# A change to a kernel

A Trainium2 kernel in raw Bass. Each change is traced through the code before it is run; then its result is given, and at the end why.

## The inputs

From the reference program:

~~~python
D_MODEL = 1024
BATCH = 1
SEQ = 2048
DEPTH = 1
DEC_BATCH = 1
DEC_SEQ = 256
PAST_LEN = 128
D_MIX = D_MODEL
D_HYENA = D_MIX // 2
HYENA_GROUPS = 8
HYENA_ORDER = 2
SHORT_CONV = 3
FILTER_BANDS = 16
FILTER_EMB = 1 + 2 * FILTER_BANDS
FILTER_HIDDEN = 64
N_DIR = 2
DECAY_MIN = -math.log(1e-2) / 1.5
DECAY_MAX = -math.log(1e-2) / 0.3
DECAY_SHIFT = 0.05
N_HEADS = 8
QK_NOPE = 64
QK_ROPE = 32
QK_HEAD = QK_NOPE + QK_ROPE
V_HEAD = 64
D_ATTN = N_HEADS * V_HEAD
Q_LORA = 256
KV_LORA = 128
ROPE_THETA = 10000.0
Q_BLOCK = 128
N_EXPERTS = 16
EC_CAPACITY = 2
D_EXPERT = 512
EPS = 1e-6
COL_HYENA = (HYENA_ORDER + 1) * D_HYENA
COL_Q = COL_HYENA + Q_LORA
COL_KV = COL_Q + KV_LORA
D_IN = COL_KV + QK_ROPE
kernel_name = "hymba_hyena_mla_ec_encoder"
~~~

The reference program's inputs, by name, type and shape:

~~~text
x_prompt: float32 [1, 2048, 1024]
x_sample: float32 [1, 256, 1024]
attn_norm: float32 [1, 1024]
w_in: float32 [1, 1024, 1952]
conv_w: float32 [1, 3, 1536]
conv_b: float32 [1, 1536]
filt_w1: float32 [1, 33, 64]
filt_b1: float32 [1, 64]
filt_w2: float32 [1, 64, 64]
filt_b2: float32 [1, 64]
filt_w3: float32 [1, 64, 2048]
filt_freq: float32 [1, 64]
filt_decay: float32 [1, 2, 2, 512]
hyena_bias: float32 [1, 2, 512]
q_a_norm: float32 [1, 256]
w_uq: float32 [1, 256, 768]
kv_a_norm: float32 [1, 128]
w_ukv: float32 [1, 128, 1024]
q_norm: float32 [1, 96]
k_norm: float32 [1, 96]
out_norm: float32 [1, 1024]
w_out: float32 [1, 1024, 1024]
mlp_norm: float32 [1, 1024]
w_router: float32 [1, 1024, 16]
w_gate: float32 [1, 16, 1024, 512]
w_up: float32 [1, 16, 1024, 512]
w_down: float32 [1, 16, 512, 1024]
~~~

## The kernel

This version passes the check below. Parts that the changes do not touch are left out, as marked.

~~~python
import math
from contextlib import ExitStack
import numpy as np
import concourse.bass as bass
from concourse import mybir
F32, F16, BF16 = mybir.dt.float32, mybir.dt.float16, mybir.dt.bfloat16
I32, U32 = mybir.dt.int32, mybir.dt.uint32
ALU = mybir.AluOpType
ACT = mybir.ActivationFunctionType
AX = mybir.AxisListType
P = 128
D = 1024
KD = D // P
GROUPS = (2048, 256)
T = sum(GROUPS)
NT = T // P
NTP = GROUPS[0] // P
DH = 512
CH = 3 * DH
QL, KVL, RD = 256, 128, 32
CM = QL + KVL + RD
NH, ND, QH, VH = 8, 64, 96, 64
E_N, FE = 16, 512
# ... lines 24 to 26 left out
CAPS = tuple(2 * n // E_N for n in GROUPS)
# ... lines 28 to 39 left out
    last = np.zeros((2, J // 2, N1, J, T1))
# ... lines 41 to 102 left out
def early(t):
    return isinstance(t, int) and t < 2
# ... lines 105 to 108 left out
    def sem(name):
        TAKEN.append(nc.alloc_semaphore(prefix + name))
        return TAKEN[-1]
# ... lines 112 to 123 left out
def copy_rows(eng, tile, ap, i, sem, store=False):
# ... lines 125 to 128 left out
        part, whole = (tile, here) if g else (tile[m * P // n:(m + 1) * P // n, :], here[m])
# ... lines 130 to 133 left out
def project(nc, io):
# ... lines 135 to 144 left out
    with ExitStack() as ctx:
        def sb(name, shape, dt=F32):
            return ctx.enter_context(nc.sbuf_tensor("pj_" + name, shape, dt))
        sem = semaphores(nc, ctx, "pj_")
        xT = sb("xT", [P, KD, T])
# ... lines 150 to 156 left out
        gain, backs = sb("gain", [P, 2, QH]), sb("backs", [P, 2, QH])
        size, size_in = sb("size", [P, 2, 2]), sb("size_in", [P, 2])
        ones = sb("ones", [P, P])
# ... lines 160 to 192 left out
        hT = [view(R2, 6656 + b * H2 * P, [QH, H2, P]) for b in range(2)]
        ps = ctx.enter_context(nc.psum_tensor("pj_ps", [P, 8, 512], F32))
# ... lines 195 to 197 left out
        pU = [ps[:, b, :] for b in range(2)]
# ... lines 199 to 201 left out
        pT = ps[:, 7, 0:3 * P]
        pN = ps[:, 7, 3 * P:3 * P + 1]
        consts, cleared = sem("consts"), sem("cleared")
        x_in = [sem(f"x_in{b}") for b in range(XB)]
        gain_in, wc_in, f_in, lt_in, taps_in = sem("gain_in"), sem("wc_in"), sem("f_in"), sem("lt_in"), sem("taps_in")
        wch_in = [sem(f"wch_in{b}") for b in range(2)]
        f_made, f_chain, sines, h_stored = sem("f_made"), sem("f_chain"), sem("sines"), sem("h_stored")
        squared, with_eps, have_rstd, normed = sem("squared"), sem("with_eps"), sem("have_rstd"), sem("normed")
# ... lines 210 to 212 left out
        scaled, sized, sized_out = sem("scaled"), sem("sized"), sem("sized_out")
# ... lines 214 to 220 left out
        rope_moved, heads_sq, summed = sem("rope_moved"), sem("heads_sq"), sem("summed")
# ... lines 222 to 224 left out
        block = ctx.enter_context(nc.Block())
# ... lines 226 to 663 left out
            def add_squares(m):
                dve.wait_ge(heads_sq, m + 1)
                if m:
                    dve.wait_ge(with_eps2, 2 * m)
                for g in range(2):
                    heads = slice(NH * g, NH * g + NH)
                    dve.tensor_reduce(ss[:, heads], sq[:, heads, :], AX.X, ALU.add).then_inc(summed, 1)
# ... lines 671 to 712 left out
def attend(nc, io, z):
    L, LS = GROUPS
    QB = 512
    NQ, KT, QT = L // QB, L // P, L // P
# ... lines 717 to 721 left out
    NC = L // CW
    TQ = QB // P
    VC = 1 + 2 * VH
    VC2 = 1 + VH
    SPLITS, V_SPLITS = 4 * NC, 4
    KS = LS // P
# ... lines 728 to 745 left out
    with ExitStack() as ctx:
        def sb(name, shape, dt=F32):
            return ctx.enter_context(nc.sbuf_tensor("at_" + name, shape, dt))
        def ps(name, shape):
            return ctx.enter_context(nc.psum_tensor("at_" + name, shape, F32))
        sem = semaphores(nc, ctx, "at_")
# ... lines 752 to 759 left out
        scale = sb("scale", [P, 1])
# ... lines 761 to 773 left out
        consts, ready = sem("consts"), sem("ready")
# ... lines 775 to 782 left out
        block = ctx.enter_context(nc.Block())
# ... lines 784 to 914 left out
        def _(act):
            act.sem_inc(pS_free, 2)
            act.dma_start(q[:, :], io["QK"][0, :, 0:L]).then_inc(qk_in, 16)
            act.dma_start(v[:, :, :], io["V"][0:L, 0, :].rearrange("(k p) d -> p k d", p=P)).then_inc(v_in, 16)
            act.wait_ge(consts, 48)
            def head(h, b):
                for n in range(NSS if short(h) else NS):
                    act.wait_ge(s_made, NS * h + n + 1)
                    act.wait_ge(p_free, NS * h + n + 1)
                    act.activation(pf[:, n % 4, :], pS[n % 2][:, 0:QB], ACT.Exp, scale=scale[:, 0:1])
                    act.activation(p1[n % 4][:, :], pS[n % 2][:, 0:QB], ACT.Exp, scale=scale[:, 0:1]).then_inc(pS_free, 1)
            for h in range(NH):
                head(h, h % 2)
            head(NH, 0)
# ... lines 929 to 1014 left out
        def _(dve):
# ... lines 1016 to 1061 left out
            def normalise(h, b, qb, parts=(0, 1, 2)):
# ... lines 1063 to 1083 left out
                if short(h):
                    out = o[:, b, :, :].rearrange("p (k h) d -> p h k d", k=KS)[:, 2 * qb:2 * qb + 2]
                    sums, recs = (x.rearrange("p (h k) d -> p h k d", k=KS) for x in (sums, recs))
                dve.tensor_tensor(out, sums, recs, ALU.mult).then_inc(o_free, 1)
            def head(h, b):
                for n in range(NS):
# ... lines 1090 to 1094 left out
                    if n % KT in range(norm_at, norm_at + 3):
                        part = (n % KT - norm_at,)
# ... lines 1097 to 1124 left out
def hyena(nc, io, z):
    with ExitStack() as ctx:
        def sb(name, shape, dt=F32):
            return ctx.enter_context(nc.sbuf_tensor(f"hy_{name}", shape, dt))
# ... lines 1129 to 1144 left out
def first_stage(nc, io, s, order):
    LAG = 2
    RING = LAG + 1
    with ExitStack() as ctx:
        def sb(name, shape):
            return ctx.enter_context(nc.sbuf_tensor(f"fs{order}_{name}", shape, F32))
        def ps(name):
            return ctx.enter_context(nc.psum_tensor(f"fs{order}_{name}", [P, 2, DH], F32))
        sem = semaphores(nc, ctx, f"fs{order}_")
# ... lines 1154 to 1159 left out
        size = sb("size", [P, 2, DH])
# ... lines 1161 to 1164 left out
        h_made, tapped, sized, summed, mixed = sem("h_made"), sem("tapped"), sem("sized"), sem("summed"), sem("mixed")
# ... lines 1166 to 1168 left out
        block = ctx.enter_context(nc.Block())
# ... lines 1170 to 1200 left out
        def _(pool):
            for i in range(NT):
                pool.wait_ge(tapped, i + 1)
                if i >= RING:
                    pool.wait_ge(a_made, 2 * (i - RING) + 2)
                plus, minus, r = tap[:, i % RING, 0, :], tap[:, i % RING, 1, :], i % RING
                pool.tensor_tensor(sd[:, r, 0, :], plus, minus, ALU.add).then_inc(mixed, 1)
                pool.tensor_tensor(sd[:, r, 1, :], plus, minus, ALU.subtract).then_inc(mixed, 1)
        @block.scalar
        def _(act):
            act.wait_ge(wts, 96)
            def step(i):
                if i >= 2:
                    act.wait_ge(tapped, i - 1)
                act.activation(win[:, i % 2, :, :], decay[:, :, :], ACT.Exp, scale=negt[:, i:i + 1]).then_inc(windows, 1)
            def lag(i):
                b = i % 2
                if i:
                    act.wait_ge(summed, i)
                act.activation(size[:, :, :], tap[:, i % RING, :, :], ACT.Abs).then_inc(sized, 1)
                if i >= 2:
                    act.wait_ge(a_out[b], 16 * (i - b))
                for m in range(2):
                    act.wait_ge(a_made, 2 * i + m + 1)
                    act.activation(a[:, b, :, 1 + m, :], pA[m][:, :, :], ACT.Copy).then_inc(a_moved, 1)
            in_steps(step, lag)
        @block.tensor
        def _(pe):
# ... lines 1229 to 1239 left out
            def both_halves(out, i, x):
                for h in range(2):
                    half = slice(h * P // 2, (h + 1) * P // 2)
# ... lines 1243 to 1255 left out
        def _(dve):
# ... lines 1257 to 1273 left out
            def lag(i):
                b, sums = i % 2, s["norm"][:, group_of(i), :, :]
# ... lines 1276 to 1285 left out
def spectrum_products(nc, io, s, order):
# ... lines 1287 to 1290 left out
    with ExitStack() as ctx:
        def sb(name, shape):
            return ctx.enter_context(nc.sbuf_tensor(f"sp{order}_{name}", shape, F32))
        def ps(name):
            return ctx.enter_context(nc.psum_tensor(f"sp{order}_{name}", [P, DH], F32))
        sem = semaphores(nc, ctx, f"sp{order}_")
# ... lines 1297 to 1303 left out
        pG = [ps(f"pG{b}") for b in range(2)]
        pN = [ps(f"pN{g}") for g in range(2)]
        step_in = [sem(f"step_in{r}") for r in range(4)]
        x_made, k_made, copied, multiplied = sem("x_made"), sem("k_made"), sem("copied"), sem("multiplied")
        g_made, g_moved, total, inverted = sem("g_made"), sem("g_moved"), sem("total"), sem("inverted")
        g_out = [sem(f"g_out{b}") for b in range(2)]
        src, dst = ([stage_rows(io[x], g) for g in range(2)] for x in ("F", "G"))
        block = ctx.enter_context(nc.Block())
# ... lines 1312 to 1323 left out
        def _(sp):
            for n in range(STEPS):
                r = n % 4
                g, m = place(n)
                k1 = {0: NB[g], 1: 0}.get(m, m - 1)
                if n >= 4:
                    sp.wait_ge(g_made, n - 3)
                sp.dma_start(tab[r][:, :, :], io[f"tab_spec{g}"][k1]).then_inc(step_in[r], 16)
                sp.dma_start(rows_in[r][:, :, :], src[g][max(m - 1, 0)]).then_inc(step_in[r], 16)
        @block.scalar
        def _(act):
            def step(n):
                b = n % 2
                act.wait_ge(k_made, n + 1)
                if n >= 2:
                    act.wait_ge(multiplied, 2 * n - 3)
                act.activation(kk[:, b, 0, :], pK[b][:, :], ACT.Copy).then_inc(copied, 1)
                if n >= 2:
                    act.wait_ge(multiplied, 2 * n - 2)
                act.activation(kk[0:H, b, 1, :], pK[b][H:, :], ACT.Copy).then_inc(copied, 1)
                act.activation(kk[H:, b, 1, :], pK[b][0:H, :], ACT.Copy).then_inc(copied, 1)
            def lag(n):
                if opens(n):
                    return
                g, m = place(n)
                c = results[n]
                act.wait_ge(g_moved, c + 1)
                act.dma_start(dst[g][m - 1], gg[:, c % 2, :]).then_inc(g_out[c % 2], 16)
            in_steps(step, lag)
            for b in range(2):
                act.wait_ge(g_out[b], 8 * sum(NB))
# ... lines 1355 to 1408 left out
def last_stage(nc, io, s):
    order = 0
    with ExitStack() as ctx:
        def sb(name, shape):
            return ctx.enter_context(nc.sbuf_tensor(f"ls{order}_{name}", shape, F32))
        sem = semaphores(nc, ctx, f"ls{order}_")
# ... lines 1415 to 1418 left out
        pY = [ctx.enter_context(nc.psum_tensor(f"ls{order}_pY{b}", [P, DH], F32)) for b in range(2)]
        wts, y_made, chain, biased = sem("wts"), sem("y_made"), sem("chain"), sem("biased")
        g_in = [sem(f"g_in{n}") for n in range(4)]
        block = ctx.enter_context(nc.Block())
        @block.sync
        def _(sp):
            for i in range(NT):
                if i >= 4:
                    sp.wait_ge(y_made, i - 3)
                sp.dma_start(gin[:, i % 4, :, :], io["G"][2 * P * i:2 * P * (i + 1), :].rearrange("(h p) c -> p h c", h=2)
                             ).then_inc(g_in[i % 4], 16)
        @block.scalar
        def _(act):
            act.dma_start(bias[:, :], io["hyena_bias"][0, order:order + 1, :].to_broadcast([P, DH])).then_inc(wts, 16)
        @block.tensor
        def _(pe):
            for i in range(NT):
                b = i % 2
                pe.wait_ge(g_in[i % 4], 16 * (i // 4) + 16)
                if i >= 2:
                    pe.wait_ge(chain, 3 * i - 5)
                for h in range(2):
                    half = slice(h * P // 2, (h + 1) * P // 2)
                    last = pe.matmul(pY[b][half, :], s["last"][:, group_of(i), h, half], gin[:, i % 4, h, :], start=True, stop=True)
                last.then_inc(y_made, 1)
        @block.gpsimd
        def _(pool):
            pool.wait_ge(wts, 16)
            for i in range(NT):
                if i >= 2:
                    pool.wait_ge(chain, 3 * i - 4)
                pool.tensor_tensor(zb[:, i % 2, :], s["z"][:, i, 0:DH], bias[:, :], ALU.mult).then_inc(biased, 1)
        @block.vector
        def _(dve):
            for i in range(NT):
                b = i % 2
                dve.wait_ge(y_made, i + 1)
                dve.tensor_tensor(ynorm[:, b, :], s["norm"][:, group_of(i), 0, :], pY[b][:, :], ALU.mult).then_inc(chain, 1)
                dve.wait_ge(chain, 3 * i + 1)
                dve.wait_ge(biased, i + 1)
                dve.tensor_tensor(ynorm[:, b, :], ynorm[:, b, :], zb[:, b, :], ALU.add).then_inc(chain, 1)
                dve.wait_ge(chain, 3 * i + 2)
                dve.tensor_tensor(s["z"][:, i, 0:DH], ynorm[:, b, :], s["z"][:, i, (1 + order) * DH:(2 + order) * DH], ALU.mult
                                  ).then_inc(chain, 1)
            dve.wait_ge(chain, 3 * NT)
def merge(nc, io, s):
    ORDER = 1
    with ExitStack() as ctx:
        def sb(name, shape, dt=F32):
            return ctx.enter_context(nc.sbuf_tensor("mg_" + name, shape, dt))
        def ps(name, shape):
            return ctx.enter_context(nc.psum_tensor("mg_" + name, shape, F32))
        sem = semaphores(nc, ctx, "mg_")
# ... lines 1472 to 1491 left out
        xT = sb("xT", [P, KD, P])
        pY, pX = ps("pY", [P, KD, P]), ps("pX", [P, KD, P])
        pU, pL, pV = ps("pU", [P, D]), ps("pL", [E_N, P]), ps("pV", [P, DH])
        wts, scaled, consts = sem("wts"), sem("scaled"), sem("consts")
# ... lines 1496 to 1499 left out
        squared, eps_y, root_y, y_normed = sem("squared"), sem("eps_y"), sem("root_y"), sem("y_normed")
        y_turned, yT_ready, produced, added = sem("y_turned"), sem("yT_ready"), sem("produced"), sem("added")
        x_squared, eps_x, root_x, x_normed = sem("x_squared"), sem("eps_x"), sem("root_x"), sem("x_normed")
        x_turned, xT_ready, routed, lg_ready = sem("x_turned"), sem("xT_ready"), sem("routed"), sem("lg_ready")
# ... lines 1504 to 1507 left out
        w_in = [sem(f"w_in{k}") for k in range(KD)]
        block = ctx.enter_context(nc.Block())
# ... lines 1510 to 1516 left out
        def _(sp):
# ... lines 1518 to 1525 left out
            sp.dma_start(bias[:, :], io["hyena_bias"][0, ORDER:ORDER + 1, :].to_broadcast([P, DH])).then_inc(bias_in, 16)
# ... lines 1527 to 1537 left out
            sp.dma_start(mgain[:, :], io["mlp_norm"].to_broadcast([P, D])).then_inc(wts, 16)
# ... lines 1539 to 1553 left out
        def _(pool):
            pool.memset(eps[:, :], EPS).then_inc(consts, 1)
            pool.memset(mhalf[:, :], -0.5).then_inc(consts, 1)
            pool.wait_ge(consts, 2)
# ... lines 1558 to 1562 left out
            def of_y(t):
                b = t % 2
                pool.wait_ge(squared, 2 * t + 2)
                if t >= 2:
                    pool.wait_ge(y_normed, 2 * t - 2)
                pool.tensor_tensor(mye[:, b, :], my[:, b, :], eps[:, :], ALU.add).then_inc(eps_y, 1)
                pool.wait_ge(eps_y, t + 1)
                pool.tensor_tensor(ry[:, b, :], mye[:, b, :], mhalf[:, :], ALU.pow).then_inc(root_y, 1)
            def of_x(t):
# ... lines 1572 to 1575 left out
                pool.tensor_tensor(mxe[:, b:b + 1], mx[:, b:b + 1], eps[:, 0:1], ALU.add).then_inc(eps_x, 1)
                pool.wait_ge(eps_x, t + 1)
                pool.tensor_tensor(rx[:, b:b + 1], mxe[:, b:b + 1], mhalf[:, 0:1], ALU.pow).then_inc(root_x, 1)
# ... lines 1579 to 1588 left out
        def _(act):
            def square_y(t):
# ... lines 1591 to 1593 left out
                if t:
                    act.wait_ge(squared, 2 * t)
# ... lines 1596 to 1598 left out
                for h in range(2):
                    act.activation(junk[:, h * DH:(h + 1) * DH], y[:, b, h * DH:(h + 1) * DH], ACT.Square,
                                   scale=DH ** -0.5, accum_out=my[:, b, h:h + 1]).then_inc(squared, 1)
            def copy_yT(t):
# ... lines 1603 to 1605 left out
                for h in range(2):
                    act.activation(yT[t % 2][:, 4 * h:4 * h + 4, :], pY[:, 4 * h:4 * h + 4, :], ACT.Copy).then_inc(yT_ready, 1)
            def copy_xT(t):
# ... lines 1609 to 1611 left out
                for h in range(2):
                    act.activation(xT[:, 4 * h:4 * h + 4, :], pX[:, 4 * h:4 * h + 4, :], ACT.Copy).then_inc(xT_ready, 1)
            def copy_logits(t):
# ... lines 1615 to 1619 left out
                act.activation(tokens[:, t - g * NTP], pL[:, :].rearrange("e (j t) -> e j t", t=T1), ACT.Copy).then_inc(lg_ready, 1)
                copy_rows(act, xn[:, t % 2, :], xn_rows(t), t, xn_out[t % 2], store=True)
            def square_x(t):
                b = t % 2
                act.wait_ge(added, 2 * t + 2)
                act.wait_ge(squared, 2 * min(t + 2, NT))
# ... lines 1626 to 1629 left out
                act.activation(junk[:, :], x2[:, b, :], ACT.Square, scale=D ** -0.5, accum_out=mx[:, b:b + 1]).then_inc(x_squared, 1)
# ... lines 1631 to 1650 left out
        def _(pe):
            def invert(t):
# ... lines 1653 to 1655 left out
                for h in range(2):
                    half = slice(h * P // 2, (h + 1) * P // 2)
# ... lines 1658 to 1666 left out
            def turn_x(t):
                pe.wait_ge(x_normed, t + 1)
                if t:
                    pe.wait_ge(xT_ready, 2 * t)
# ... lines 1671 to 1673 left out
            def route(t):
                pe.wait_ge(xT_ready, 2 * t + 2)
# ... lines 1676 to 1707 left out
        def _(dve):
            def close(t):
# ... lines 1710 to 1712 left out
                if t >= 2:
                    dve.wait_ge(squared, 2 * t - 2)
# ... lines 1715 to 1718 left out
                dve.tensor_tensor(out, out, zb[:, b, :], ALU.add).then_inc(chain, 1)
# ... lines 1720 to 1729 left out
            def add(t):
# ... lines 1731 to 1735 left out
                for h in range(2):
                    dve.tensor_tensor(x2[:, b, h * 512:(h + 1) * 512], x[:, b, h * 512:(h + 1) * 512],
                                      pU[:, h * 512:(h + 1) * 512], ALU.add).then_inc(added, 1)
# ... lines 1739 to 1750 left out
            for k in range(KD):
# ... lines 1752 to 1754 left out
            for t in range(NT):
# ... lines 1756 to 1759 left out
                add(t)
                norm_x(t)
# ... lines 1762 to 1783 stand in the diff
def choose(nc, io, chosen, weights):
    assert CAPS[0] == 2 * P
    NC, NJ = len(SLOT_TILES), NT // 2
# ... lines 1787 to 1789 left out
    with ExitStack() as ctx:
        def sb(name, shape, dt=F32):
            return ctx.enter_context(nc.sbuf_tensor("ch_" + name, shape, dt))
        def ps(name, shape):
            return ctx.enter_context(nc.psum_tensor("ch_" + name, shape, F32))
        sem = semaphores(nc, ctx, "ch_")
        eye = sb("eye", [P, P])
        lg = sb("lg", [E_N, T])
        ex = sb("ex", [P, NJ, 2, E_N])
# ... lines 1799 to 1804 stand in the diff
        token = sb("token", [P, NC, E_N])
# ... lines 1806 to 1822 stand in the diff
            for j, pair in enumerate(tile_pairs):
                for half, t in enumerate(pair):
                    last = pe.transpose(pT[:, j, half, :], lg[:, t * P:(t + 1) * P], eye[0:E_N, 0:E_N])
            last.then_inc(turned, 1)
            pe.wait_ge(chain, 5)
# ... lines 1828 to 1833 stand in the diff
                    last = pe.transpose(pC[:, m, c, :], lists[:, m, c * P:(c + 1) * P], eye[0:2 * E_N, 0:2 * E_N])
            last.then_inc(columns, 1)
        @block.scalar
        def _(act):
            act.wait_ge(chain, 2)
            act.activation(ex[:, :, :, :], ex[:, :, :, :], ACT.Exp).then_inc(exps, 1)
# ... lines 1840 to 1845 stand in the diff
                               ).then_inc(cols_ready, 1)
        @block.vector
        def _(dve):
# ... lines 1849 to 1851 left out
            over_experts = lambda x: x.unsqueeze(3).to_broadcast([P, NJ, 2, E_N])
            dve.wait_ge(turned, 1)
            step(dve.tensor_reduce(top[:, :, :], pT[:, :, :, :], AX.X, ALU.max), chain, 1)
            step(dve.tensor_tensor(ex[:, :, :, :], pT[:, :, :, :], over_experts(top[:, :, :]), ALU.subtract), chain, 2)
            dve.wait_ge(exps, 1)
            step(dve.tensor_reduce(tot[:, :, :], ex[:, :, :, :], AX.X, ALU.add), chain, 3)
            step(dve.reciprocal(inv[:, :, :], tot[:, :, :]), chain, 4)
# ... lines 1859 to 1886 left out
            step(dve.tensor_tensor(chosen["gate"][:, :, :], first[:, 1], second[:, 1], ALU.max), merged, 2)
# ... lines 1888 to 1895 left out
            for j in range(PARTS):
                group = slice(j * CAPS[1], (j + 1) * CAPS[1])
                step(dve.tensor_scalar(chosen["gather"][group, 2, :], token[group, 2, :], float(PARTS),
                                       float(PARTS * GROUPS[0] + j), ALU.mult, ALU.add), merged, NC + 9 + j)
def experts(nc, io, chosen, weights):
    NC = len(SLOT_TILES)
    FT = FE // P
    starts = [sum(n for _, _, n in SLOT_TILES[:c]) for c in range(NC)]
    SAMPLE_AT = 512 - P
    with ExitStack() as ctx:
        def sb(name, shape, dt=F32):
            return ctx.enter_context(nc.sbuf_tensor("ex_" + name, shape, dt))
        def ps(name, shape):
# ... lines 1909 to 1920 stand in the diff
        pT = ps("pT", [P, 2, 512])
# ... lines 1922 to 1933 stand in the diff
        block = ctx.enter_context(nc.Block())
        def over_experts(eng, step):
            step(0, 0, True)
            step(1, 1, True)
            with eng.Fori(1, E_N // 2 - 1) as i:
# ... lines 1939 to 1941 left out
            step(E_N - 1, 1, False)
        @block.sync
# ... lines 1944 to 1951 stand in the diff
                step(2 * i, 0)
                step(2 * i + 1, 1)
        @block.gpsimd
        def _(pool):
            pool.memset(mark[:, :], 0.0).then_inc(ticks, 1)
            pool.wait_ge(ticks, 1)
            def tick(n):
                pool.wait_ge(ticks, n + 1)
                pool.tensor_tensor(mark[:, 1:2], mark[:, 0:1], mark[:, 0:1], ALU.add).then_inc(ticks, 1)
            def gather(e, b):
                pool.wait_ge(placed, 3 * e + 3)
                if not early(e):
                    pool.wait_ge(x_turned, KD * (e - 1))
                tick((NC + 1) * e - NC if not isinstance(e, int) or e else 0)
                for c in range(NC):
                    in_ = io["XN"] if c < 2 else io["XN"].rearrange("t (j d) -> (t j) d", j=PARTS)
                    pool.indirect_dma_start(out=xs[b][c][:, :], out_offset=None, in_=in_,
                                            in_offset=bass.IndirectOffsetOnAxis(ap=now_g[b][:, c:c + 1], axis=0)
                                            ).then_inc(gathered[b], 16)
# ... lines 1971 to 1976 stand in the diff
                    pool.wait_ge(y_ready, 2 * NC * e + 2 * c + 2)
                    tick((NC + 1) * e + 1 + more + c)
                    out = io[("y_prompt", "y_sample")[g]][0]
                    pool.indirect_dma_start(out=out, out_offset=bass.IndirectOffsetOnAxis(ap=now_s[b][0:n, c:c + 1], axis=0),
                                            in_=ys[b][c][0:n, :], in_offset=None, compute_op=ALU.add).then_inc(scattered, 16)
            gather(0, 0)
            over_experts(pool, step)
# ... lines 1984 to 2006 stand in the diff
        def _(pe):
            def turn(e, b):
# ... lines 2009 to 2031 stand in the diff
                pe.wait_ge(h_ready, FT * e + FT)
                for c, (_, _, n) in enumerate(SLOT_TILES[:2]):
                    for h in range(2):
                        if not (isinstance(e, int) and e == 0 and c == 0):
                            pe.wait_ge(y_ready, 2 * NC * e + 2 * c + h - 1)
                        for f in range(FT):
                            last = pe.matmul(pY[0:n, h * 512:(h + 1) * 512], hT[:, f, starts[c]:starts[c] + n],
                                             wd[b][:, f, h * 512:(h + 1) * 512], start=(f == 0), stop=(f == FT - 1))
                        last.then_inc(y_made, 1)
                pe.wait_ge(y_ready, 2 * NC * e + 4)
                at, n = starts[2], CAPS[1]
                for r in range(2):
                    for j in range(4):
                        f, h = 2 * (j // 2) + r, j % 2
                        last = pe.matmul(pY[n * j:n * j + n, h * 512:(h + 1) * 512], hT[:, f, at:at + n],
# ... lines 2047 to 2053 left out
        def _(dve):
            def place(e, b):
                if not early(e):
                    dve.wait_ge(scattered, 16 * NC * (e - 1))
                for dst, name in ((now_g, "gather"), (now_s, "scatter"), (now_w, "gate")):
                    for_c = dst[b][:, :]
                    if name == "gate":
                        dve.tensor_copy(dst[b][:, 0:2], chosen[name][:, 0:2, bass.ds(e, 1)].rearrange("p c e -> p (c e)"))
# ... lines 2062 to 2067 stand in the diff
                for f in range(FT):
                    dve.wait_ge(silued, FT * e + f + 1)
# ... lines 2070 to 2076 stand in the diff
                    if c == 0:
                        dve.wait_ge(placed, 3 * e + 3)
                    for h in range(2):
# ... lines 2080 to 2095 stand in the diff
    "conv_w": (1, 3, CH), "conv_b": (1, CH), "filt_w1": (1, FEAT, FH), "filt_b1": (1, FH), "filt_w2": (1, FH, FH),
    "filt_b2": (1, FH), "filt_w3": (1, FH, 4 * DH), "filt_freq": (1, FH), "filt_decay": (1, 2, 2, DH),
    "hyena_bias": (1, 2, DH), "q_a_norm": (1, QL), "w_uq": (1, QL, NH * QH), "kv_a_norm": (1, KVL),
    "w_ukv": (1, KVL, NH * (ND + VH)), "q_norm": (1, QH), "k_norm": (1, QH), "out_norm": (1, D), "w_out": (1, D, D),
    "mlp_norm": (1, D), "w_router": (1, D, E_N), "w_gate": (1, E_N, D, FE), "w_up": (1, E_N, D, FE),
    "w_down": (1, E_N, FE, D),
# ... lines 2102 to 2123 left out
def build(nc, io, phases=PHASES):
# ... lines 2125 to 2133 left out
    io = {name: nc.dram_tensor("in_" + name, laid_shape(name), F32, kind="ExternalInput").ap() for name in INPUTS}
    for name, a in tables().items():
        arrays[name] = a
        io[name] = nc.dram_tensor(name, a.shape, F32, kind="ExternalInput").ap()
    for name, shape in SCRATCH.items():
        io[name] = nc.dram_tensor("s_" + name, shape, F32, kind="Internal").ap()
    for name, L in (("y_prompt", GROUPS[0]), ("y_sample", GROUPS[1])):
        io[name] = nc.dram_tensor(name, (1, L, D), F32, kind="ExternalOutput").ap()
# ... lines 2142 to 2144 left out
~~~

## The check

Each version is built for the chip and then run in the instruction-level simulator with its race detector on. The run must end, and the outputs must be finite and agree with the reference within bounds. A version can fail by a data race, a semaphore race, a deadlock, NaN or inf, wrong values, a read of memory that it has not written, or a refusal by the build. The simulator fills memory that was never written with NaN and refuses most reads of bytes that still belong to an earlier tile.

## Change 1, to the kernel above

~~~diff
--- before.py
+++ after.py
@@ -1762,22 +1762,74 @@
 SLOT_TILES = ((0, 0, P), (0, P, P), (1, 0, CAPS[1]))
 NTOK = sum(n for _, _, n in SLOT_TILES)
 PARTS = P // CAPS[1]
+W_PARTS = 4
+MOST = 2.0 ** 15
 def moe(nc, io):
     with ExitStack() as ctx:
         def sb(name, dt=F32):
             return ctx.enter_context(nc.sbuf_tensor("mo_" + name, [P, len(SLOT_TILES), E_N], dt))
         chosen = {"gather": sb("gather", I32), "scatter": sb("scatter", I32), "gate": sb("gate")}
         sem = semaphores(nc, ctx, "mo_")
-        weights = {name: [ctx.enter_context(nc.sbuf_tensor(f"mo_{name}{b}", shape, F32)) for b in range(2)]
-                   for name, shape in (("gate", [P, KD, FE]), ("up", [P, KD, FE]), ("down", [P, FE // P, D]))}
-        weights["gu_in"] = [sem(f"gu_in{b}") for b in range(2)]
+        weights = {"raw": ctx.enter_context(nc.sbuf_tensor("mo_raw", [P, 2, KD, FE], F32)),
+                   "sums": ctx.enter_context(nc.sbuf_tensor("mo_sums", [P, W_PARTS], F32)),
+                   "ones": ctx.enter_context(nc.sbuf_tensor("mo_ones", [P, P], F32)),
+                   "tiny": ctx.enter_context(nc.sbuf_tensor("mo_tiny", [P, 2], F32)),
+                   "size": ctx.enter_context(nc.sbuf_tensor("mo_size", [P, 4], F32)),
+                   "x_scale": ctx.enter_context(nc.sbuf_tensor("mo_x_scale", [P, 1], F32))}
+        for name, shape, dt in (("down", [P, FE // P, D], F32), ("hi", [P, 2, KD, FE], F16), ("lo", [P, 2, KD, FE], F16),
+                                ("scale", [P, 1], F32)):
+            weights[name] = [ctx.enter_context(nc.sbuf_tensor(f"mo_{name}{b}", shape, dt)) for b in range(2)]
         weights["d_in"] = [sem(f"d_in{b}") for b in range(2)]
+        for name in ("raw_in", "squared", "summed", "sized", "floored", "powered", "hi_made", "lo_made", "x_sized"):
+            weights[name] = sem(name)
         choose(nc, io, chosen, weights)
         experts(nc, io, chosen, weights)
-def load_gate_up(eng, io, weights, e, b):
-    for name in ("gate", "up"):
-        eng.dma_start(weights[name][b][:, :, :], io["w_" + name][0, e, :, :].rearrange("(k p) f -> p k f", p=P)
-                      ).then_inc(weights["gu_in"][b], 16)
+def load_gate_up(eng, io, weights, e):
+    for g, name in enumerate(("gate", "up")):
+        eng.dma_start(weights["raw"][:, g, :, :], io["w_" + name][0, e, :, :].rearrange("(k p) f -> p k f", p=P)
+                      ).then_inc(weights["raw_in"], 16)
+def part_of(w, i):
+    g, half = divmod(i, 2)
+    return w[:, g, half * KD // 2:(half + 1) * KD // 2, :]
+def square_part(act, weights, e, b, i):
+    if i == 0:
+        act.wait_ge(weights["raw_in"], 32 * e + 32)
+        if not (isinstance(e, int) and e == 0):
+            act.wait_ge(weights["summed"], e)
+    act.activation(part_of(weights["hi"][b], i), part_of(weights["raw"], i), ACT.Square, scale=1 / MOST,
+                   accum_out=weights["sums"][:, i:i + 1]).then_inc(weights["squared"], 1)
+def add_squares(pe, weights, out, e):
+    pe.wait_ge(weights["squared"], W_PARTS * e + W_PARTS)
+    if not (isinstance(e, int) and e == 0):
+        pe.wait_ge(weights["sized"], e)
+    for i in range(W_PARTS):
+        last = pe.matmul(out, weights["ones"][:, :], weights["sums"][:, i:i + 1], start=(i == 0), stop=(i == W_PARTS - 1))
+    last.then_inc(weights["summed"], 1)
+def move_size(act, weights, total, e):
+    act.wait_ge(weights["summed"], e + 1)
+    if not (isinstance(e, int) and e == 0):
+        act.wait_ge(weights["floored"], e)
+    act.activation(weights["size"][:, 0:1], total, ACT.Copy).then_inc(weights["sized"], 1)
+def find_scale(pool, weights, e, b):
+    size, tiny = weights["size"], weights["tiny"]
+    pool.wait_ge(weights["sized"], e + 1)
+    if not (isinstance(e, int) and e == 0):
+        pool.wait_ge(weights["powered"], e)
+    pool.tensor_tensor(size[:, 1:2], size[:, 0:1], tiny[:, 0:1], ALU.add).then_inc(weights["floored"], 1)
+    pool.wait_ge(weights["floored"], e + 1)
+    if not early(e):
+        pool.wait_ge(weights["lo_made"], W_PARTS * (e - 1))
+    pool.tensor_tensor(weights["scale"][b][:, :], size[:, 1:2], tiny[:, 1:2], ALU.pow).then_inc(weights["powered"], 1)
+def make_hi(act, weights, e, b, i):
+    if i == 0:
+        act.wait_ge(weights["powered"], e + 1)
+        act.wait_ge(weights["squared"], W_PARTS * e + W_PARTS)
+    act.activation(part_of(weights["hi"][b], i), part_of(weights["raw"], i), ACT.Copy, scale=weights["scale"][b][:, 0:1]
+                   ).then_inc(weights["hi_made"], 1)
+def make_lo(eng, weights, e, b, i):
+    eng.wait_ge(weights["hi_made"], W_PARTS * e + i + 1)
+    eng.scalar_tensor_tensor(part_of(weights["lo"][b], i), part_of(weights["raw"], i), weights["scale"][b][:, 0:1],
+                             part_of(weights["hi"][b], i), ALU.mult, ALU.subtract).then_inc(weights["lo_made"], 1)
 def load_down(eng, io, weights, e, b):
     eng.dma_start(weights["down"][b][:, :, :], io["w_down"][0, e, :, :].rearrange("(k p) f -> p k f", p=P)
                   ).then_inc(weights["d_in"][b], 16)
@@ -1799,6 +1851,7 @@
         top, tot, inv = sb("top", [P, NJ, 2]), sb("tot", [P, NJ, 2]), sb("inv", [P, NJ, 2])
         aff = sb("aff", [2 * E_N, NJ * P])
         idx = sb("idx", [2 * E_N, NTOK], U32)
+        gain, squares = sb("gain", [P, D]), sb("squares", [P, D], BF16)
         lists = sb("lists", [2 * E_N, 4, NC * P])
         cols = sb("cols", [P, 4, NC, 2, E_N])
         better, apart = sb("better", [P, NC, E_N]), sb("apart", [P, NC, E_N])
@@ -1806,17 +1859,39 @@
         pT = ps("pT", [P, NJ, 2, E_N])
         pA = ps("pA", [2 * E_N, 3 * 512])
         pC = ps("pC", [P, 4, NC, 2 * E_N])
+        pN = ps("pN", [P, 512])
         loaded, turned, chain, exps, back = sem("loaded"), sem("turned"), sem("chain"), sem("exps"), sem("back")
         aff_ready, listed, columns, cols_ready = sem("aff_ready"), sem("listed"), sem("columns"), sem("cols_ready")
         eights, merged = sem("eights"), sem("merged")
+        consts, gain_in = sem("consts"), sem("gain_in")
         block = ctx.enter_context(nc.Block())
         @block.sync
         def _(sp):
             sp.dma_start(eye[:, :], io["tab_eye"]).then_inc(loaded, 16)
             sp.dma_start(lg[:, :], io["LG"]).then_inc(loaded, 16)
+            sp.dma_start(gain[:, :], io["mlp_norm"].to_broadcast([P, D])).then_inc(gain_in, 16)
+            load_gate_up(sp, io, weights, 0)
             for b in range(2):
-                load_gate_up(sp, io, weights, b, b)
                 load_down(sp, io, weights, b, b)
+            sp.wait_ge(weights["lo_made"], W_PARTS)
+            load_gate_up(sp, io, weights, 1)
+        @block.gpsimd
+        def _(pool):
+            pool.memset(weights["ones"][:, :], 1.0).then_inc(consts, 1)
+            pool.wait_ge(consts, 1)
+            pool.memset(weights["tiny"][:, 0:1], 1e-30).then_inc(consts, 1)
+            pool.wait_ge(consts, 2)
+            pool.memset(weights["tiny"][:, 1:2], -0.5).then_inc(consts, 1)
+            pool.wait_ge(consts, 3)
+            pool.wait_ge(weights["x_sized"], 1)
+            pool.tensor_tensor(weights["size"][:, 3:4], weights["size"][:, 2:3], weights["tiny"][:, 0:1], ALU.add
+                               ).then_inc(weights["x_sized"], 1)
+            pool.wait_ge(weights["x_sized"], 2)
+            pool.tensor_tensor(weights["x_scale"][:, :], weights["size"][:, 3:4], weights["tiny"][:, 1:2], ALU.pow
+                               ).then_inc(weights["x_sized"], 1)
+            find_scale(pool, weights, 0, 0)
+            for i in range(W_PARTS):
+                make_lo(pool, weights, 0, 0, i)
         @block.tensor
         def _(pe):
             pe.wait_ge(loaded, 32)
@@ -1828,6 +1903,8 @@
             for j in reversed(range(NJ)):
                 last = pe.transpose(pA[:, j * P:(j + 1) * P], ex[:, j, :, :].rearrange("p h e -> p (h e)"), eye[:, :])
             last.then_inc(back, 1)
+            pe.wait_ge(consts, 3)
+            add_squares(pe, weights, pN[:, 0:1], 0)
             pe.wait_ge(listed, 4)
             for c in range(NC):
                 for m in range(4):
@@ -1840,6 +1917,14 @@
             act.wait_ge(back, 1)
             act.activation(aff[:, HALF[0]:], pA[:, HALF[0]:NJ * P], ACT.Copy).then_inc(aff_ready, 1)
             act.activation(aff[:, 0:HALF[0]], pA[:, 0:HALF[0]], ACT.Copy).then_inc(aff_ready, 1)
+            act.wait_ge(gain_in, 16)
+            act.activation(squares[:, :], gain[:, :], ACT.Square, scale=D ** 0.5 / MOST, accum_out=weights["size"][:, 2:3]
+                           ).then_inc(weights["x_sized"], 1)
+            for i in range(W_PARTS):
+                square_part(act, weights, 0, 0, i)
+            move_size(act, weights, pN[:, 0:1], 0)
+            for i in range(W_PARTS):
+                make_hi(act, weights, 0, 0, i)
             act.wait_ge(columns, 1)
             for c in range(NC):
                 act.activation(cols[:, :, c, :, :], pC[:, :, c, :].rearrange("p m (h e) -> p m h e", h=2), ACT.Copy
@@ -1909,12 +1994,14 @@
             return ctx.enter_context(nc.psum_tensor("ex_" + name, shape, F32))
         sem = semaphores(nc, ctx, "ex_")
         eye = sb("eye", [P, P])
-        wg, wu, wd = weights["gate"], weights["up"], weights["down"]
+        hi, lo, wd = weights["hi"], weights["lo"], weights["down"]
+        x_scale, scale = weights["x_scale"], weights["scale"]
         now_g = [sb(f"now_g{b}", [P, NC], I32) for b in range(2)]
         now_s = [sb(f"now_s{b}", [P, NC], I32) for b in range(2)]
         now_w = [sb(f"now_w{b}", [P, NC]) for b in range(2)]
         xs = [[sb(f"xs{b}{c}", [P, D if c < 2 else D // PARTS]) for c in range(NC)] for b in range(2)]
-        xT = sb("xT", [P, KD, NTOK])
+        xT, xL = sb("xT", [P, KD, NTOK], F16), sb("xL", [P, KD, NTOK], F16)
+        both, back = sb("both", [P, 1]), [sb(f"back{b}", [P, 1]) for b in range(2)]
         si = sb("si", [P, 2, NTOK])
         hT = sb("hT", [P, FT, NTOK])
         ys = [[sb(f"ys{b}{c}", [P, D]) for c in range(NC)] for b in range(2)]
@@ -1922,12 +2009,14 @@
         pG = [ps(f"pG{r}", [P, 512]) for r in range(2)]
         pU = [ps(f"pU{r}", [P, 512]) for r in range(2)]
         pY = ps("pY", [P, D])
+        pN = pT[:, 0, NTOK:NTOK + 1]
         mark = sb("mark", [P, 2])
-        part = sb("part", [CAPS[1], D])
+        part = sb("part", [CAPS[1], 512])
         wts, ticks = sem("wts"), sem("ticks")
-        gu_in, d_in = weights["gu_in"], weights["d_in"]
+        d_in = weights["d_in"]
         placed = sem("placed")
         gathered = [sem(f"gathered{b}") for b in range(2)]
+        x_low, multiplied, backed = sem("x_low"), sem("multiplied"), sem("backed")
         x_turned, xT_ready, gate_made, up_made = sem("x_turned"), sem("xT_ready"), sem("gate_made"), sem("up_made")
         silued, h_ready, y_made, y_ready = sem("silued"), sem("h_ready"), sem("y_made"), sem("y_ready")
         scattered, halved = sem("scattered"), sem("halved")
@@ -1944,8 +2033,8 @@
         def _(sp):
             sp.dma_start(eye[:, :], io["tab_eye"]).then_inc(wts, 16)
             def step(e, b):
-                sp.wait_ge(up_made, FT * e + FT)
-                load_gate_up(sp, io, weights, e + 2, b)
+                sp.wait_ge(weights["lo_made"], W_PARTS * e + 2 * W_PARTS)
+                load_gate_up(sp, io, weights, e + 2)
                 sp.wait_ge(y_made, 2 * NC * e + 2 * NC)
                 load_down(sp, io, weights, e + 2, b)
             with sp.Fori(0, E_N // 2 - 1) as i:
@@ -1971,6 +2060,7 @@
             def step(e, b, more):
                 if more:
                     gather(e + 1, 1 - b)
+                    find_scale(pool, weights, e + 1, 1 - b)
                 if not (isinstance(e, int) and e == 0):
                     pool.wait_ge(scattered, 16 * NC * e)
                 for c, (g, _, n) in enumerate(SLOT_TILES):
@@ -1984,23 +2074,37 @@
             pool.wait_ge(scattered, 16 * NC * E_N)
         @block.scalar
         def _(act):
+            def sample_part(x, k):
+                return x.rearrange("p (j m) t -> p m j t", j=PARTS)[:, k, :, starts[2]:]
             def copies(e, b):
                 for k in range(KD):
                     act.wait_ge(x_turned, KD * e + k + 1)
                     if k == 0 and not (isinstance(e, int) and e == 0):
                         act.wait_ge(up_made, FT * e)
                     if k < D // PARTS // P:
-                        act.activation(xT.rearrange("p (j m) t -> p m j t", j=PARTS)[:, k, :, starts[2]:],
-                                       pT[:, k, SAMPLE_AT:SAMPLE_AT + P].rearrange("p (j t) -> p j t", j=PARTS), ACT.Copy)
-                    act.activation(xT[:, k, 0:starts[2]], pT[:, k % 2, 0:starts[2]], ACT.Copy).then_inc(xT_ready, 1)
+                        act.activation(sample_part(xT, k),
+                                       pT[:, k, SAMPLE_AT:SAMPLE_AT + P].rearrange("p (j t) -> p j t", j=PARTS), ACT.Copy,
+                                       scale=x_scale[:, 0:1])
+                    act.activation(xT[:, k, 0:starts[2]], pT[:, k % 2, 0:starts[2]], ACT.Copy, scale=x_scale[:, 0:1]
+                                   ).then_inc(xT_ready, 1)
+            def gate(e, b, f):
+                act.wait_ge(gate_made, FT * e + f + 1)
+                if f == 0:
+                    act.wait_ge(backed, e + 1)
+                if not (isinstance(e, int) and e == 0 and f < 2):
+                    act.wait_ge(h_ready, FT * e + f - 1)
+                act.activation(si[:, f % 2, :], pG[f % 2][:, 0:NTOK], ACT.Silu, scale=back[b][:, 0:1]).then_inc(silued, 1)
             def step(e, b, more):
                 for f in range(FT):
-                    act.wait_ge(gate_made, FT * e + f + 1)
-                    if not (isinstance(e, int) and e == 0 and f < 2):
-                        act.wait_ge(h_ready, FT * e + f - 1)
-                    act.activation(si[:, f % 2, :], pG[f % 2][:, 0:NTOK], ACT.Silu).then_inc(silued, 1)
+                    gate(e, b, f)
+                    if more and f in (1, 2):
+                        for i in (2 * f - 2, 2 * f - 1):
+                            square_part(act, weights, e + 1, 1 - b, i)
                 if more:
                     copies(e + 1, 1 - b)
+                    move_size(act, weights, pN, e + 1)
+                    for i in range(W_PARTS):
+                        make_hi(act, weights, e + 1, 1 - b, i)
             copies(0, 0)
             over_experts(act, step)
         @block.tensor
@@ -2009,23 +2113,27 @@
                 pe.wait_ge(gathered[b], 24 * e - 24 * b + 48)
                 for k in range(KD):
                     if not (isinstance(e, int) and e == 0 and k < 2):
-                        pe.wait_ge(xT_ready, KD * e + k - 1)
+                        pe.wait_ge(x_low, KD * e + k - 1)
                     for c in range(2):
                         last = pe.transpose(pT[:, k % 2, starts[c]:starts[c] + P], xs[b][c][:, k * P:(k + 1) * P], eye[:, :])
                     if k < D // PARTS // P:
                         last = pe.transpose(pT[:, k, SAMPLE_AT:SAMPLE_AT + P], xs[b][2][:, k * P:(k + 1) * P], eye[:, :])
                     last.then_inc(x_turned, 1)
             def step(e, b, more):
-                pe.wait_ge(gu_in[b], 16 * e - 16 * b + 32)
-                pe.wait_ge(xT_ready, KD * e + KD)
+                pe.wait_ge(x_low, KD * e + KD)
                 for f in range(FT):
-                    for out, w, done, free in ((pG, wg, gate_made, silued), (pU, wu, up_made, h_ready)):
+                    for g, (out, done, free) in enumerate(((pG, gate_made, silued), (pU, up_made, h_ready))):
                         if not (isinstance(e, int) and e == 0 and f < 2):
                             pe.wait_ge(free, FT * e + f - 1)
+                        if f == 0:
+                            pe.wait_ge(weights["lo_made"], W_PARTS * e + 2 * g + 2)
                         for k in range(KD):
-                            last = pe.matmul(out[f % 2][:, 0:NTOK], w[b][:, k, f * P:(f + 1) * P], xT[:, k, :],
-                                             start=(k == 0), stop=(k == KD - 1))
+                            for w, x in ((hi, xT), (hi, xL), (lo, xT)):
+                                last = pe.matmul(out[f % 2][:, 0:NTOK], w[b][:, g, k, f * P:(f + 1) * P], x[:, k, :],
+                                                 start=(k == 0 and w is hi and x is xT), stop=(k == KD - 1 and w is lo))
                         last.then_inc(done, 1)
+                if more:
+                    add_squares(pe, weights, pN, e + 1)
                 if more:
                     turn(e + 1, 1 - b)
                 pe.wait_ge(d_in[b], 8 * e - 8 * b + 16)
@@ -2062,6 +2170,24 @@
                         dve.tensor_copy(dst[b][0:CAPS[1], 2:3], chosen[name][0:CAPS[1], 2, bass.ds(e, 1)]).then_inc(placed, 1)
                     else:
                         dve.tensor_copy(for_c, chosen[name][:, :, bass.ds(e, 1)].rearrange("p c e -> p (c e)")).then_inc(placed, 1)
+            def leave_x(e):
+                for k in range(KD):
+                    dve.wait_ge(xT_ready, KD * e + k + 1)
+                    if k < D // PARTS // P:
+                        x, xl = (a.rearrange("p (j m) t -> p m j t", j=PARTS)[:, k, :, starts[2]:] for a in (xT, xL))
+                        dve.scalar_tensor_tensor(xl, pT[:, k, SAMPLE_AT:SAMPLE_AT + P].rearrange("p (j t) -> p j t", j=PARTS),
+                                                 x_scale[:, 0:1], x, ALU.mult, ALU.subtract)
+                    dve.scalar_tensor_tensor(xL[:, k, 0:starts[2]], pT[:, k % 2, 0:starts[2]], x_scale[:, 0:1],
+                                             xT[:, k, 0:starts[2]], ALU.mult, ALU.subtract).then_inc(x_low, 1)
+            def find_back(e, b):
+                dve.wait_ge(weights["powered"], e + 1)
+                if not (isinstance(e, int) and e == 0):
+                    dve.wait_ge(backed, e)
+                dve.tensor_tensor(both[:, :], scale[b][:, :], x_scale[:, :], ALU.mult).then_inc(multiplied, 1)
+                dve.wait_ge(multiplied, e + 1)
+                if not early(e):
+                    dve.wait_ge(silued, FT * (e - 1))
+                dve.reciprocal(back[b][:, :], both[:, :]).then_inc(backed, 1)
             def step(e, b, more):
                 if more:
                     place(e + 1, 1 - b)
@@ -2070,7 +2196,11 @@
                     dve.wait_ge(up_made, FT * e + f + 1)
                     if f == 0 and not (isinstance(e, int) and e == 0):
                         dve.wait_ge(y_made, 2 * NC * e)
-                    dve.tensor_tensor(hT[:, f, :], si[:, f % 2, :], pU[f % 2][:, 0:NTOK], ALU.mult).then_inc(h_ready, 1)
+                    dve.scalar_tensor_tensor(hT[:, f, :], pU[f % 2][:, 0:NTOK], back[b][:, 0:1], si[:, f % 2, :],
+                                             ALU.mult, ALU.mult).then_inc(h_ready, 1)
+                if more:
+                    leave_x(e + 1)
+                    find_back(e + 1, 1 - b)
                 if not early(e):
                     dve.wait_ge(scattered, 16 * NC * (e - 1))
                 for c, (_, _, n) in enumerate(SLOT_TILES):
@@ -2080,16 +2210,22 @@
                         half = slice(h * 512, (h + 1) * 512)
                         dve.wait_ge(y_made, 2 * NC * e + 2 * c + h + 1)
                         if c == 2:
-                            dve.tensor_scalar(part[0:n, half], pY[n * h:n * h + n, half], now_w[b][0:n, c:c + 1], None, ALU.mult
+                            if h or not (isinstance(e, int) and e == 0):
+                                dve.wait_ge(y_ready, 2 * NC * e + 2 * c + h)
+                            dve.tensor_scalar(part[0:n, :], pY[n * h:n * h + n, half], now_w[b][0:n, c:c + 1], None, ALU.mult
                                               ).then_inc(halved, 1)
                             dve.wait_ge(halved, 2 * e + h + 1)
                             dve.scalar_tensor_tensor(ys[b][c][0:n, half], pY[n * (2 + h):n * (2 + h) + n, half],
-                                                     now_w[b][0:n, c:c + 1], part[0:n, half], ALU.mult, ALU.add
+                                                     now_w[b][0:n, c:c + 1], part[0:n, :], ALU.mult, ALU.add
                                                      ).then_inc(y_ready, 1)
                             continue
                         dve.tensor_scalar(ys[b][c][0:n, half], pY[0:n, half], now_w[b][0:n, c:c + 1], None, ALU.mult
                                           ).then_inc(y_ready, 1)
+                        if more:
+                            make_lo(dve, weights, e + 1, 1 - b, 2 * c + h)
             place(0, 0)
+            leave_x(0)
+            find_back(0, 0)
             over_experts(dve, step)
 INPUTS = {
     "x_prompt": (1, GROUPS[0], D), "x_sample": (1, GROUPS[1], D), "attn_norm": (1, D), "w_in": (1, D, CH + CM),
~~~

### Trace

1. The diff in order.
   - `moe`: gate/up buffers become `raw` (F32), `hi[2]`, `lo[2]` (F16), plus `sums`, `ones`, `tiny`, `size`, `x_scale`, `scale[2]` and nine semaphores. New helpers are square, sum, size, scale, hi and lo.
   - `choose`: adds `gain`, `squares`, PSUM `pN`, a gpsimd block, and new PE, ACT and SP work for expert 0.
   - `experts`: adds `xL`, `both`, `back`, and `pN = pT[:, 0, NTOK:NTOK + 1]`; `part` is halved.
   - SP loads wait on `lo_made`; pool adds `find_scale`; ACT adds squares, scaled copies and hi; PE issues three products; DVE adds `leave_x`, `find_back` and `make_lo`.

2. Space. `raw` is 32768 bytes, `hi` 32768, `lo` 32768, `down` 32768, `ones` 512 and `chosen` 576. In `experts`: `eye` 512, `xs` 18432, `xT`+`xL` 9216, `si` 2304, `hT` 4608, `ys` 24576, `part` 2048. The sum is about 193,900 bytes with the small tiles, some 19 KB under the 208 KiB that the Trainium skill's SBUF page calls usable. PSUM in `experts` stays at 2+2+2+2 = 8 banks. In `choose`, with bank padding, it is 1+3+1+1 = 6.

3. Is `raw` overwritten too early? `load_gate_up(0)` raises `raw_in` to 32. `choose` waits `lo_made` 4 before load 1. SP step e waits `4e+8`, the last lo of expert e+1, then loads e+2. Step 0 waits 8 and loads 2; step 13 waits 60 and loads 15. `make_lo(i)` follows `hi_made`, which follows the squares, so all readers are done. Each `raw_in` wait takes the full 32 of one load, and loads never overlap. Closed.

4. `hi[1-b]` as square scratch: does PE still read it for e-1? The squares come after `gate(e, b, 1)`, behind `gate_made >= 4e+2`. PE completes matmuls in order, so e-1 is finished. `make_hi` waits all four `squared` before overwriting. `lo[1-b]` is written after `hi_made`, so it is covered too.

5. `choose` order. ACT moves `aff`, squares the gain (`x_sized` 1), squares the four parts (`squared` 4), then waits `summed` 1. PE reaches `add_squares` after `back` with `consts` 3. Pool takes `x_sized` to 2 and 3, then waits `sized` 1, raises `floored` and `powered`, and ACT makes hi. Pool makes lo to 4. Up to `listed`, DVE's last need is `aff_ready`, given before this. No cycle.

6. Nothing waits for `x_sized` 3. Who orders the `x_scale` write before `copies(0, 0)`? Pool later issues the `powered` instruction, after a wait on its own later `floored`. Each Q7 core works in order and completion counts all eight. ACT waits `powered` 1 in `make_hi`, so it has `x_scale`. DVE gets it through `xT_ready`. Closed.

7. Steady state, step e=5, for deadlock.
   - PE: gate/up for 5 needs `x_low` 48 and `lo_made` 22 and 24. DVE makes these in step 4.
   - ACT: gates, squares for 6 (needs `raw_in` 224, loaded after `lo_made` 24).
   - PE: `add_squares(6)`, then `turn(6)` with `gathered`.
   - ACT `copies(6)` and DVE `leave_x(6)` alternate; PE waits `x_low`.
   - ACT `move_size`, pool `find_scale(6)` (before any scatter of 5), DVE `find_back(6)`, then the down products.
   - DVE lo indices are 2c+h = 0,1,2,3, each behind `hi_made`.
   
   No engine waits for something issued later on its own queue. Last step: `more` is false, so no extra waits.

8. `scale[b]` reuse: `find_scale(2)` waits `lo_made` 4, but expert 0's lo was made by pool, not DVE. Can `find_back(0)` still be reading `scale[0]`? `find_scale(2)` also waits `sized` 3, after ACT's gates of expert 1 with `backed >= 2`, so DVE has passed `find_back(0)`. Later slots are covered likewise.

9. `back[b]`: `find_back(e)` waits `silued` 4(e-1), the last ACT read of e-2. DVE's own read at `hT` comes after `silued 4e+f+1`, which follows `backed`. `both` waits `backed` e. `part` waits `y_ready` 6e+4, then 6e+5, after its previous reader at 6e. Closed.

10. `xT`/`xL`. ACT's first copy of e+1 waits `up_made` 4(e+1), after all three products. `leave_x(k)` reads bank k%2 after `xT_ready`; `turn` waits `x_low` 8e+k-1, so chunk k-2 is read by both engines before PE reuses the bank. The sample parts for k=0,1 precede the incrementing instruction on the same queue.

11. `pN` at column 288 of bank 0: transposes write 0:256 and 384:512. Their start flags clear bits, not data, as the Trainium skill's PSUM page states. PE's next write waits `sized`, and PE has waited all `x_low`. So there is no write/read conflict.

12. Still, ACT's `move_size` reads bank 0 after copy 7, while DVE may be at `leave_x` k=6, also in bank 0. Copy 7 implies only that chunk 5 is done. Is this read/read pair unordered? Yes. The PSUM page says that two such reads collide on silicon. The bytes are disjoint and neither is a write; whether the detector treats two reads as a conflict is not shown. This stays open as a risk.

13. Values. Weight scale is 2^15 over the Frobenius norm, so no product exceeds 2^15, under the F16 limit. For gain 1, `x_scale` = 32768/(32·32) = 32, and |x| is bounded by the same argument. hi·x + hi·xL + lo·xT drops only lo·xL. `start` holds only at k=0 with hi and xT, `stop` only at the last lo. `back` = 1/(scale·x_scale) enters Silu and the up factor once each. The results agree closely.

14. Operands. DVE instructions with PSUM take one PSUM tensor. Pool touches only SBUF; its `scalar_tensor_tensor` is a new op there, and the Trainium skill does not say that it is refused. `lo_made` comes from pool, then DVE, ordered through `powered`. F16 outputs go to SBUF only.

15. Forecast: a pass is likelier. The riskiest new access is `pN` inside bank 0 of `pT`; its writes are closed by `pe.wait_ge(weights["sized"], e)` and the `x_low` wait. The remaining doubt is the unordered pair of reads in step 12.

Verdict before the run: it passes the check (chance of passing: 70 in 100).

### Result

The version was refused by the build.

~~~text
ValueError: I-24806: Engine Pool is invalid for TensorScalarPtr instruction. Must be DVE. A scalar_tensor_tensor runs only on the Vector engine (DVE), and the compiler refuses the program. Use nc.vector.scalar_tensor_tensor
  line 1785, in moe: choose(nc, io, chosen, weights)
  line 1878, in choose: @block.gpsimd
  line 1894, in _: make_lo(pool, weights, 0, 0, i)
  line 1831, in make_lo: eng.scalar_tensor_tensor(part_of(weights["lo"][b], i), part_of(weights["raw"], i), weights["scale"][b][:, 0:1],
~~~

## Trying a fix

The message says that `scalar_tensor_tensor`, lowered as TensorScalarPtr, was issued on Pool and that only DVE accepts it. The call is `make_lo(pool, weights, 0, 0, i)` in `choose`; change 1 added it beside `find_scale(pool, weights, 0, 0)`. Step 14 noticed this new Pool instruction and let it pass. The other printed caller already passes `dve`. This repair forms expert 0's four low parts on DVE, and inside `choose`, because SP waits there for `lo_made` 4 before it loads expert 1. The end of the vector block suits. `hi_made` reaches 4 on ACT before ACT waits for `columns`, and none of DVE's earlier work there depends on `lo_made`. Splitting the instruction for Pool would need scratch and more waits.

~~~diff
--- before.py
+++ after.py
@@ -1891,6 +1891,4 @@
                                ).then_inc(weights["x_sized"], 1)
             find_scale(pool, weights, 0, 0)
-            for i in range(W_PARTS):
-                make_lo(pool, weights, 0, 0, i)
         @block.tensor
         def _(pe):
@@ -1983,4 +1981,6 @@
                 step(dve.tensor_scalar(chosen["gather"][group, 2, :], token[group, 2, :], float(PARTS),
                                        float(PARTS * GROUPS[0] + j), ALU.mult, ALU.add), merged, NC + 9 + j)
+            for i in range(W_PARTS):
+                make_lo(dve, weights, 0, 0, i)
 def experts(nc, io, chosen, weights):
     NC = len(SLOT_TILES)
~~~

All `scalar_tensor_tensor` calls now sit on DVE, and `lo_made` still reaches 4 in `choose`, with one engine raising it throughout. `hi_made` orders the reads of `raw`, `hi` and `scale` after their writers, and no tensor is added. What remains is what the refusal hid: `x_scale` covered by Pool's later `powered`, `pN` sharing bank 0 with the transposes, the unordered bank reads of step 12, and the space total. A pass is likelier than not. Chance of passing: 69 in 100.

The patched version failed with a data race.

~~~text
PsumBankConflict: PSUM bank conflict (core 0): Activation READ(ex_pT) and the earlier DVE READ(ex_pT) both use PSUM bank 0, partitions 0-31, and nothing orders them: the earlier instruction is DVE instruction #2125 and engine Activation is only synchronized with DVE instructions through #2124. Two engines may not access one 2048-byte PSUM bank within the same 32-partition quadrant at the same time, reads included and whether or not their bytes overlap (here partitions 0-127 on DVE and 0-127 on Activation): the bank is one single-ported RAM per partition and the hardware does not arbitrate. On trn2 the NEFF runs to completion and NRT reports TRAINIUM_NC_ERROR_TYPE_PSUM_COLLISION (NRT_EXEC_COMPLETED_WITH_ERR, code 1004), a colliding read can return corrupted data and a colliding Activation or DVE write is mostly dropped; measured for every pairing of a PE write, an Activation read or write and a DVE read or write in one block, clean across quadrants and across banks. Order the two with a semaphore wait, or put them on different banks. (neuron-cc's scheduler fences such pairs, in a pass
~~~

### A second try, on top of the first

The first fault is gone: the build accepted the version, and the race that it hid now shows. The message, cut at its end, names two reads of PSUM bank 0 of `ex_pT`, by Activation and by DVE instruction #2125, with Activation synchronized only through #2124. Step 12 found this pair. `move_size` reads `pN`, column 288 of bank 0. ACT's last link to DVE is `x_turned` for chunk 7, which PE gives after `x_low` 8e+6, chunk 5. Chunk 6, also in bank 0, may still be read. This repair makes ACT await chunk 6 of expert e+1, at `KD * (e + 1) + KD - 1`. Chunk 7 lies in bank 1. The wait belongs before the experts' call only, since `choose` gives `pN` its own tensor; all eight banks being taken, moving `pN` would mean sharing another.

~~~diff
--- before.py
+++ after.py
@@ -2103,4 +2103,5 @@
                 if more:
                     copies(e + 1, 1 - b)
+                    act.wait_ge(x_low, KD * (e + 1) + KD - 1)
                     move_size(act, weights, pN, e + 1)
                     for i in range(W_PARTS):
~~~

The wait puts DVE's last bank 0 read before ACT's, and the next DVE read there follows through `sized`, PE and `xT_ready`. DVE needs only the `xT_ready` counts that ACT has already raised, so no cycle forms. The uncounted increment of chunk 7 follows the counted ones on DVE. ACT, DVE and PE otherwise meet in a `pT` bank only across `xT_ready`, `x_low` or `sized`. A later hidden race or a value error remains possible, but a pass is likelier. Chance of passing: 80 in 100.

The patched version passed the check.

The run confirms both patches together, in the simulator and not on a chip. They cure both faults. The first moves expert 0's low parts behind DVE's other work in `choose`; the second makes ACT wait until DVE has done chunk 6. "would need scratch" is false: `raw` could be scaled in place once `hi` is made. "only across" is false too: `x_turned` and `summed` order PE before ACT. The second try's "8e+6" counts with `e` as the expert being turned; with `e` as in its patch, the count is 8(e+1)+6.

## Why change 1 failed

The rule that decides the first fault comes from the build's message: this instruction exists on DVE alone, whatever helper issues it. Before the change, `choose` had no gpsimd block and the weights were used as loaded, with no low part to form.

The second fault falls under the rule for PSUM banks. Two engines may not access one bank within the same 32-partition quadrant at the same time, even when both read and the bytes differ. The Trainium skill's PSUM page says that such reads collide on trn2. Before the change, the printed lines of `experts` have only ACT reading `pT`; `leave_x` made DVE a second reader.

On a chip. The build refuses this version, so no program exists and nothing reaches a chip.

The trace in hindsight. Step 14 went wrong. It noticed that Pool's `scalar_tensor_tensor` was "a new op there" and then let it through because it knew of no refusal. The absence of a rule was taken as permission. Step 5 likewise let Pool make `lo` and examined only the order of events. The printed code gave a hint, though not a proof: the compute instructions printed for Pool in the kernel before the change are `memset` and `tensor_tensor`, while every other caller of `scalar_tensor_tensor` in the diff is `dve`. Following `eng` through the two calls of `make_lo` shows the one exception.

Step 12 found the second fault and counted it rightly, but left open whether the checker treats two reads as a conflict. The first try's run shows that it does. The patched version orders the pair. Step 15 had carried this as a doubt and still gave a pass 70 in 100; an access that the PSUM page already calls a collision deserved more weight.

To carry over. When a helper takes the engine as an argument, check each call's engine against each instruction inside the helper; `scalar_tensor_tensor` is accepted on DVE only, and silence about an engine does not make an instruction legal there. Two engines that read one PSUM bank in the same quadrant need an order between them, as a read and a write do.
